# A change to a kernel

A Trainium2 kernel in raw Bass. Each change is traced through the code before it is run; then its result is given, and at the end why.

## The inputs

From the reference program:

~~~python
D_MODEL = 1024
BATCH = 1
SEQ = 512
DEPTH = 2
ATT_HEADS = 8
ATT_KV_GROUPS = 2
ATT_HPG = ATT_HEADS // ATT_KV_GROUPS
HEAD_DIM = 64
D_ATT = ATT_HEADS * HEAD_DIM
D_KV = ATT_KV_GROUPS * HEAD_DIM
N_BRANCH = 3
CMP_LEN = 32
CMP_STRIDE = 16
CMP_HIDDEN = 256
SLC_BLOCK = 64
SLC_TOPN = 16
WINDOW = 512
Q_BLOCK = 128
SEL_FORCE = 1.0e4
REL_BUCKETS = 32
REL_MAX_DIST = 128
GMLP_GROUPS = 4
GMLP_GROUP_DIM = 64
D_GMLP = GMLP_GROUPS * GMLP_GROUP_DIM
GMLP_CHUNK = 128
SSM_HEADS = 4
SSM_HEAD_DIM = 64
D_SSM = SSM_HEADS * SSM_HEAD_DIM
SSM_GROUPS = 2
SSM_STATE = 128
SSM_CONV = 4
SSM_CHUNK = 256
D_XBC = D_SSM + 2 * SSM_GROUPS * SSM_STATE
D_MIX = D_ATT + D_GMLP + D_SSM
D_ATT_IN = D_ATT + 6 * D_KV + ATT_HEADS * N_BRANCH
D_GMLP_IN = 2 * D_GMLP
D_SSM_IN = D_SSM + D_XBC + SSM_HEADS
D_IN = D_ATT_IN + D_GMLP_IN + D_SSM_IN
D_FF = 2816
N_SUB = 3
ALPHA = (2 * DEPTH) ** 0.25
BETA = (8 * DEPTH) ** -0.25
LN_EPS = 1e-5
_first_inputs = first_inputs
D_MIX_2 = D_MODEL
def setup_inputs(seed=0):
    out = dict(first_inputs(seed))
    for name, value in second_inputs(seed + 1).items():
        if name != "x":
            out[name + "_2"] = value
    return out
def setup_inputs(seed=0):
    import zlib
    import numpy as np
    out = dict(_drawn_inputs(seed))
    spreads = {}
    factors = {'dn_norm_g_2': 5.558, 'sc_norm_g_2': 3.063, 'norm2_g_2': 2.956, 'final_norm_g_2': 2.863}
    for name, (base, spread) in spreads.items():
        noise = np.random.default_rng([zlib.crc32(name.encode()), seed]).standard_normal(out[name].shape)
        drawn = base * np.exp(spread * noise) if base else spread * noise
        out[name] = __import__('jax').numpy.asarray(drawn.astype(out[name].dtype))
    for name, factor in factors.items():
        out[name] = (out[name] * factor).astype(out[name].dtype)
    return out
~~~

## The kernel

This version passes the check below. Parts that the changes do not touch are left out, as marked.

~~~python
import math
from collections import namedtuple
from contextlib import ExitStack, contextmanager
import numpy as np
import concourse.bass as bass
from concourse import mybir
F32 = mybir.dt.float32
F32R = mybir.dt.float32r
ALU = mybir.AluOpType
ACT = mybir.ActivationFunctionType
AX = mybir.AxisListType
P = 128
# ... lines 13 to 15 left out
DT = D // P
# ... lines 17 to 22 left out
HEADS, GROUPS, HD = 8, 2, 64
HPG = HEADS // GROUPS
KV = GROUPS * HD
N_BRANCH = 3
# ... lines 27 to 44 left out
DH, DHD, DCONV = 4, 128, 4
# ... lines 46 to 122 left out
    for _ in range(n):
# ... lines 124 to 337 left out
class Ada:
    def __init__(self, M, I, columns, finished):
        self.columns, self.finished = columns, finished
        self.M, self.I, self.pieces = M, I, len(columns) * (DT // ADA_K)
# ... lines 342 to 373 left out
    def places(self):
        at, out = 0, []
        for part, l, s in self.finished:
            out.append((part, l, s, at))
            at += 16 if part == "shift" else 8
        return out, at
    def finish_dve(self, dve, S):
# ... lines 381 to 383 left out
        for part, l, s, at in self.places()[0]:
            shift, scale, gate = (self.sums[:, 24 * s + 8 * w:24 * s + 8 * (w + 1)] for w in range(3))
            bias = [M.columns[:, l, 24 * s + 8 * w:24 * s + 8 * (w + 1)] for w in range(3)]
            first, second = M.mod[:, at:at + 8], M.mod[:, at + 8:at + 16]
# ... lines 388 to 409 left out
    def store(self, sp, S):
        sp.wait_ge(S.mod_copied, 1)
        for part, l, s, at in self.places()[0]:
            w, n = (slice(0, 2), 16) if part == "shift" else (slice(2, 3), 8)
            sp.dma_start(self.M.mod_dram[l, s, w].rearrange("w (d n) -> (w d) n", n=P),
                         self.M.mod_rows[at:at + n, :]).then_inc(S.mod_stored, 16)
# ... lines 416 to 437 left out
        sb = tensors(nc, memory, tag + "_")
# ... lines 439 to 718 left out
        sb = tensors(nc, memory, tag + "_")
# ... lines 720 to 742 left out
def ffn(nc, M, I, tag, w_gate, w_up, w_down, boundary, mine, ahead=None, ada=None, residual=None, hid=None, carried=True):
# ... lines 744 to 746 left out
    with ExitStack() as memory, stage(nc, tag, signals, mine) as (block, S):
        sb, sr = tensors(nc, memory, tag + "_"), rounded(nc, memory, tag + "_")
# ... lines 749 to 790 left out
        if ada:
            @block.gpsimd
            def _(pool):
                for n in range(ada.pieces):
# ... lines 795 to 798 left out
        ada_at = [f * ada.pieces // ada_last for f in range(ada_last + 1)] if ada else None
# ... lines 800 to 930 left out
def load_chunk(sp, M, landed, pieces, c):
    slot = M.raw[:, c % 2].rearrange("p (k n) -> p k n", k=DT)
    for cols, src in pieces[c]:
        sp.dma_start(slot[:, :, cols], src).then_inc(landed[c % 2], 16)
def chunks_ahead(nc, M, tag, pieces):
    first = lambda M: M.raw[:, 0].rearrange("p (k n) -> p k n", k=DT)[:, :, 0:P]
    return Ahead(nc, tag, lambda sp, landed: [load_chunk(sp, M, landed, pieces, c) for c in range(2)], first=first, count=16 * len(pieces[0]))
class Chunks:
    WIDTH = 256
    FIRST = [slice(0, HALF), slice(HALF, DT)]
    def __init__(self, nc, memory, tag, M, pieces, landed):
        self.M, self.pieces, self.landed = M, pieces, landed
        self.raw = M.raw[:].rearrange("p s (k n) -> p s k n", k=DT)
        self.high, self.low = (rounded(nc, memory, tag + "_")(name, 2, DT, self.WIDTH) for name in ("w_high", "w_low"))
        self.width = [max(cols.stop for cols, _ in p) for p in pieces]
        self.landings = [16 * sum(len(pieces[j]) for j in range(c % 2, c + 1, 2)) for c in range(len(pieces))]
    def load_all(self, sp, S, first, ahead):
        for c in range(first, len(self.pieces)):
# ... lines 949 to 952 left out
            load_chunk(sp, self.M, self.landed, self.pieces, c)
        if ahead is not None:
            sp.wait_ge(S.w_split, len(self.pieces) - 1)
# ... lines 956 to 976 left out
def project(nc, M, I, tag, chunks, tiles, others=(), mine=None, ahead=None, dve_steps=None, act_steps=None, residual=None, pe_steps=None,
            banks=8, more="", last_others=(), late_others=(), taps=(), residual_from=1):
    last_tile = [max(n for n, t in enumerate(tiles) if t[0] == c) for c in range(len(chunks))]
    engine_of = [t[3] for t in tiles]
# ... lines 981 to 984 left out
    with ExitStack() as memory, stage(nc, tag, signals, mine) as (block, S):
# ... lines 986 to 1013 left out
        def _(pe):
            for n, (c, cols, i, _, _) in enumerate(tiles):
                if pe_steps and n in pe_steps:
                    pe_steps[n](pe, S)
                if c and tiles[n - 1][0] != c:
# ... lines 1019 to 1035 left out
        def _(act):
            W.first_high(act, S)
            W.round_high(act, S, 1)
            for n, (c, _, i, engine, evacuate) in enumerate(tiles):
# ... lines 1040 to 1048 left out
        def _(dve):
# ... lines 1050 to 1052 left out
            for n, (c, _, i, engine, evacuate) in enumerate(tiles):
# ... lines 1054 to 1074 left out
EARLY, LATE = [0, 12, 4, 5, 1], [9, 10, 11, 2, 3, 6, 7, 8]
# ... lines 1076 to 1078 left out
def mixer1_tiles(A, order):
# ... lines 1080 to 1088 left out
                    tensor=half.tensor, offset=half.offset + parity,
                    ap=[list(half.ap[0]), [2, CMP_LEN // 2], [CMP_STRIDE, N_CMP]]))
            return ins
        return evacuate
    def copy_to(dst):
        return lambda dve, ps, i: dve.tensor_copy(dst, ps[:, 0:dst.shape[-1]])
    def act_tile(dst, a, n):
        return lambda act, ps, i: act.copy(dst[:, i, a:a + n], ps[:, 0:n])
    tiles = [(a // 2, cols(P * (a % 2), P), None, "act", q_tile(a)) for a in range(HPG)]
    tiles += [(2 + j, cols(P * g, P), None, "dve", blocks(j, g)) for j in range(2) for g in range(GROUPS)]
    tiles += [(4, cols(P, KV), None, "act", lambda act, ps, i: act.copy(A.vT[:, 0, :], ps))]
    tiles += [(4, cols(0, P), None, "dve", copy_to(A.ksT[:]))]
    tiles += [(5, cols(P, KV), None, "act", lambda act, ps, i: act.copy(A.vT[:, 1, :], ps))]
    tiles += [(5, cols(0, P), None, "dve", copy_to(A.kwT[:]))]
    tiles += [(6 + half, cols(0, 256), i, "act", act_tile(A.uv, 256 * half, 256))
              for half in range(2) for i in range(TT)]
    tiles += [(8, cols(P * c, P), None, "act", lambda act, ps, i, c=c: act.copy(A.zT[:, c, :], ps)) for c in range(D_SSM // P)]
    tiles += [(9 + c // 2, cols(P * (c % 2), P), None, "dve", copy_to(A.raw[:, c, SCONV - 1:])) for c in range(XT)]
    tiles += [(12, cols(0, n_gates + SH), None, "act", lambda act, ps, i: act.copy(A.gates_dtT, ps[0:n_gates + SH, :]))]
    return [(order.index(c), *rest) for chunk in order for c, *rest in tiles if c == chunk]
def mixer1_project(nc, M, A, I, l, mine, ahead, residual):
    others = [(A.ws[:], I.gmlp_ws[l].rearrange("g t s -> t g s"))]
    others += [(A.cmp_pos[:, j, :], I.cmp_pe[l, j].rearrange("(m r) d -> (r d) m", r=2)) for j in range(2)]
    others += [(A.cmp_w2[:, j, :, g, :], I.cmp_w2[l, j].rearrange("(m p) d -> p m d", p=P))
               for j in range(2) for g in range(GROUPS)]
    others += [(A.cmp_b[HD * j:HD * (j + 1), :], I.cmp_b1[l, j].partition_broadcast(HD)) for j in range(2)]
    others += [(A.d_skip[HD * (h % 2):HD * (h % 2 + 1), h // 2:h // 2 + 1], I.ssm_d[l, h:h + 1].partition_broadcast(HD)) for h in range(SH)]
    others += [(A.norm_g[:], I.ssm_norm_g[l].rearrange("(g p) -> p g", p=P)),
               (A.conv_w[:], I.ssm_conv_w[l].rearrange("j (c p) -> p j c", p=P)),
               (A.conv_b[:], I.ssm_conv_b[l].rearrange("(c p) -> p c", p=P)),
               (A.ws_b[:], I.gmlp_bs[l].rearrange("g p -> p g"))]
    others += [(dst[:], vector[l].partition_broadcast(P)) for dst, vector in (
        (A.dt_bias, I.ssm_dt_bias), (A.a_log, I.ssm_a_log),
        (A.ln_g, I.gmlp_ln_g), (A.ln_b, I.gmlp_ln_b))]
    tiles, n_gates = mixer1_tiles(A, EARLY), HEADS * N_BRANCH
    n_gate = [n for n, t in enumerate(tiles) if t[0] == EARLY.index(12)][0]
    turned = M.ps[:, 7, 0:TT * (n_gates + SH)].rearrange("p (i n) -> p i n", i=TT)
    def turn_gates(pe, S):
        pe.wait_ge(S.act_evacuated, n_gate + 1)
        for i in range(TT):
            mm = pe.transpose(turned[:, i, :], A.gates_dtT[:, i * P:(i + 1) * P], M.ident[0:n_gates + SH, 0:n_gates + SH])
        mm.then_inc(S.gates_turned, 1)
    def gates(act, S):
        act.wait_ge(S.gates_turned, 1)
        act.activation(A.gates[:], turned[:, :, 0:n_gates], ACT.Sigmoid)
        act.copy(A.dt[:], turned[:, :, n_gates:])
    n_values = [min(n for n, t in enumerate(tiles) if t[0] == EARLY.index(c)) for c in (4, 5)]
    by_act = lambda n: sum(t[3] == "act" for t in tiles[:n + 1])
    def turn_values(b):
        def step(pe, S):
            pe.wait_ge(S.act_evacuated, by_act(n_values[b]))
            for i in range(TT):
                mm = pe.transpose(M.ps[:, 2 + b, i * P:(i + 1) * P], A.vT[:, b, i * P:(i + 1) * P], M.ident[:])
            mm.then_inc(S.values_turned, 1)
        return step
    def values(b):
        def step(act, S):
            act.wait_ge(S.values_turned, b + 1)
            act.copy((A.vs, A.vw)[b][:].rearrange("p i n -> p (i n)"), M.ps[:, 2 + b, :])
        return step
    project(nc, M, I, f"proj1_{l}", mixer1_part(I.w_in[l], EARLY), tiles, others=others, mine=mine, ahead=ahead,
            residual=residual, banks=7, more=" gates_turned values_turned",
            pe_steps={n_gate + 2: turn_gates, n_values[0] + 2: turn_values(0), n_values[1] + 2: turn_values(1)},
            act_steps={n_gate + 2: gates, n_values[0] + 2: values(0), n_values[1] + 2: values(1)},
            last_others=[(M.bias[:], M.bias_dram, ahead.landed[2])], residual_from=0)
PAIRS = CMP_LEN // 2
def compression_load(sp, M, landed, cmp_w1, n):
    slot = M.raw[:, n % 2].rearrange("p (m n) -> p m n", m=PAIRS // 2)
    src = cmp_w1[n % 2].rearrange("(m p) n -> p m n", p=P)[:, PAIRS // 2 * (n // 2):PAIRS // 2 * (n // 2 + 1), :]
    sp.dma_start(slot, src).then_inc(landed[n % 2], 16)
def compression_ahead(nc, M, tag, cmp_w1):
    return Ahead(nc, tag, lambda sp, landed: [compression_load(sp, M, landed, cmp_w1, n) for n in range(2)])
PIECES = 4
def dense_plan(tiles, room):
    pieces = []
    for n, t in enumerate(tiles):
        wide = t[2] is None
        step = 2 if wide else 4
        pieces += [((n, k, k + step), step * (0.68 if wide else 0.36)) for k in range(0, DT, step)]
    scale, plan, spent, given, at = sum(cost for _, cost in pieces) / sum(room), [], 0.0, 0.0, 0
# ... lines 1169 to 1175 stand in the diff
        plan.append(here)
    plan[-1] += [piece for piece, _ in pieces[at:]]
    return plan
def mixer1_attend(nc, M, A, I, l, mine, ahead):
# ... lines 1180 to 1186 stand in the diff
    last_tile = [max(n for n, t in enumerate(tiles) if t[0] == c) for c in range(len(chunks))]
    engine_of = [t[3] for t in tiles]
    def evacuated(n):
        return engine_of[:n + 1].count(engine_of[n])
    signals = ("scores biased shifted probs turned first_copied second_copied pv weights weights_turned weights_copied summed mixed norm_chain product act_evacuated dve_evacuated "
               "cleared conv_chain convolved dt_chain dt_size dt_exp dt_plus dt_ln first_high first_split "
               "placed half_used v_gelu v_chain var_ready root_ready sums_col ws_turned" + SPLIT_SIGNALS)
    with ExitStack() as memory, stage(nc, f"attn_{l}", signals, mine) as (block, S):
        sb = tensors(nc, memory, f"attn_{l}_")
        W = Chunks(nc, memory, f"attn_{l}", M, chunks, mine.landed)
        first_tile = [min(n for n, t in enumerate(tiles) if t[0] == c) for c in range(len(chunks))]
        split_count = lambda c: 1 + PIECES * (c - 1)
        turned, top, shift = sb("turned", 2, GROUPS, T), sb("top", 4, GROUPS), sb("shift", 4, GROUPS)
        sums, denom = sb("sums", 4, GROUPS, 2), sb("denom", 4, 2, GROUPS)
        weights = sb("weights", 2, 2, P)
        done = {"act": S.act_evacuated, "dve": S.dve_evacuated}
        tile_of = lambda m: pairs[m // 2]
        keys = lambda m: (tile_of(m)[0] + 1) * P
        prob_rows = sb("probs", 6, T)
        probs = lambda m, g: prob_rows[:, 2 * (m % 3) + g, 0:keys(m)]
        acc = A.silz[:].rearrange("p i n -> p (i n)").rearrange("p (r t) -> p r t", t=T)
        first_silz = min(n for n, t in enumerate(tiles) if t[0] == LATE.index(8))
        last_uv = first_silz - 1
        xbc = A.raw[:, :, SCONV - 1:]
        @block.sync
        def _(sp):
            for c in range(2, len(chunks)):
                if c == 2:
                    sp.wait_ge(S.first_split, DT)
                else:
                    sp.wait_ge(S.w_split, split_count(c - 2))
                load_chunk(sp, M, mine.landed, chunks, c)
            sp.wait_ge(S.w_split, split_count(len(chunks) - 1))
            ahead.load(sp)
            sp.wait_ge(S.half_used, 1)
            for n in range(2, 4):
                compression_load(sp, M, ahead.landed, I.cmp_w1[l], n)
        @block.tensor
        def _(pe):
            def scores(m):
                i, a = tile_of(m)
                kT = (A.ksT, A.kwT)[m % 2]
                if m >= 1:
                    pe.wait_ge(S.biased, m)
                for g in range(GROUPS):
                    rows = slice(HD * g, HD * (g + 1))
                    mm = pe.matmul(M.ps[:, g, 0:keys(m)], A.qT[rows, a, i * P:(i + 1) * P], kT[rows, 0:keys(m)], start=True, stop=True)
                mm.then_inc(S.scores, 1)
            def turn(m):
                i, a = tile_of(m)
                pe.wait_ge(S.probs, m + 1)
                if m >= 1:
                    pe.wait_ge(S.first_copied, m)
                    pe.wait_ge(S.second_copied, m)
                for g in range(GROUPS):
                    for j in range(i + 1):
                        mm = pe.transpose(M.ps[:, 2 + g, j * P:(j + 1) * P], probs(m, g)[:, j * P:(j + 1) * P], M.ident[:])
                    mm.then_inc(S.turned, 1)
            def values(m):
                i, a = tile_of(m)
                p, b = m // 2, m % 2
                v = (A.vs, A.vw)[b]
                pe.wait_ge(S.first_copied, m + 1)
                pe.wait_ge(S.second_copied, m + 1)
                if b == 0 and p >= 2:
                    pe.wait_ge(S.mixed, p - 1)
                for j in range(i + 1):
                    for g in range(GROUPS):
                        mm = pe.matmul(M.ps[HD * g:HD * (g + 1), 4 + p % 2, P * b:P * (b + 1)], v[:, j, HD * g:HD * (g + 1)],
                                       turned[:, b, g, j * P:(j + 1) * P], start=(j == 0), stop=(j == i), skip_group_check=True)
                mm.then_inc(S.pv, 1)
            def turn_weights(p):
                pe.wait_ge(S.weights, p + 1)
                for b in range(2):
                    mm = pe.transpose(M.ps[:, 4 + p % 2, P * (2 + b):P * (3 + b)],
                                      weights[:, p % 2, b, :], M.ident[:])
                mm.then_inc(S.weights_turned, 1)
            def dense(half):
                for n, begin, end in (plan[half] if half < 2 * N else []):
                    c, cols, i, _, _ = tiles[n]
                    if begin == 0 and n and tiles[n - 1][0] != c:
                        pe.wait_ge(S.w_split, split_count(c))
                    if begin == 0 and n >= 2:
                        pe.wait_ge(done[engine_of[n - 2]], evacuated(n - 2))
                    for k in range(begin, end):
                        if n == 0:
                            pe.wait_ge(S.first_split, k + 1)
                        w = W.parts(c, k, cols)
                        if i is None:
                            mm = product(pe, M.ps[:, 6 + n % 2, :], w, (M.h_high[:, k, :], M.h_low[:, k, :]), k == 0, k == DT - 1)
                        else:
                            tokens = slice(i * P, (i + 1) * P)
                            mm = product(pe, M.ps[:, 6 + n % 2, 0:cols.stop - cols.start],
                                         (M.h_high[:, k, tokens], M.h_low[:, k, tokens]), w, k == 0, k == DT - 1)
                    if end == DT:
                        mm.then_inc(S.product, 1)
            def first_compression(pairs):
                if 0 in pairs:
                    last = max(n for n in range(len(tiles)) if n % 2 == 0)
                    pe.wait_ge(done[engine_of[last]], evacuated(last))
                    pe.wait_ge(S.placed, 2)
                    for j in range(2):
                        pe.wait_ge(ahead.landed[j], 16)
                for q in pairs:
                    mm = compression_products(pe, M, A, 0, q)
                if PAIRS // 2 - 1 in pairs:
                    mm.then_inc(S.half_used, 1)
            def sums_col():
                pe.wait_ge(S.biased, 2 * N)
                tri = M.tri[:, 3 * P:]
                pe.matmul(M.ps[:, 0, 0:TT * SH], tri[:, 0:P], A.a[:].rearrange("p i h -> p (i h)"), start=True, stop=False,
                          skip_group_check=True)
                for j in range(TT - 1):
                    n = TT - 1 - j
                    mm = pe.matmul(M.ps[:, 0, SH * (j + 1):SH * TT].rearrange("p (i h) -> p i h", i=n), M.ones[:],
                                   A.a[:, j, :].unsqueeze(1).to_broadcast([P, n, SH]), start=False, stop=(n == 1), skip_group_check=True)
                mm.then_inc(S.sums_col, 1)
            def turn_ws():
# ... lines 1305 to 1313 stand in the diff
                if p < N:
                    scores(2 * p + 1)
                if p == N:
                    first_compression(range(PAIRS // 4, PAIRS // 2))
# ... lines 1318 to 1324 stand in the diff
                    sums_col()
                    turn_ws()
                if p >= 1:
                    values(2 * p - 1)
                    turn_weights(p - 1)
        def evacuate(engine, e, half):
            for n in (ended(half - 1) if 1 <= half <= 2 * N else []):
                if engine_of[n] == engine:
                    e.wait_ge(S.product, n + 1)
                    if n == first_silz:
                        e.wait_ge(S.convolved, XT)
                    tiles[n][4](e, M.ps[:, 6 + n % 2, :], tiles[n][2]).then_inc(done[engine], 1)
        def next_pieces(half):
            due = []
            for c in range(2, len(chunks)):
                begin = half_of[last_tile[c - 2]] + 1
                end = max(begin, start_of[first_tile[c]] - 1)
                due += [(c, q) for q in range(PIECES) if min(begin + q, end) == half]
            return due
        def piece(c, q):
            ks, cols = slice(q * DT // PIECES, (q + 1) * DT // PIECES), slice(0, W.width[c])
            return tuple(w[:, c % 2, ks, cols] for w in (W.high, W.low, W.raw))
        @block.scalar
        def _(act):
            def exps(m):
                p, b = m // 2, m % 2
                act.wait_ge(S.shifted, m + 1)
                for g in range(GROUPS):
                    ins = act.activation(probs(m, g), probs(m, g), ACT.Exp, bias=shift[:, m % 4, g:g + 1],
                                         accum_out=sums[:, p % 4, g, b:b + 1])
                ins.then_inc(S.probs, 1)
            def copy(m):
                act.wait_ge(S.turned, 2 * m + 1)
                if m >= 2:
                    act.wait_ge(S.pv, m - 1)
                act.copy(turned[:, m % 2, 0, 0:keys(m)], M.ps[:, 2, 0:keys(m)]).then_inc(S.first_copied, 1)
            def copy_weights(p):
                act.wait_ge(S.weights_turned, p + 1)
                act.copy(weights[:, p % 2].rearrange("p b n -> p (b n)"), M.ps[:, 4 + p % 2, 2 * P:]).then_inc(S.weights_copied, 1)
            def dense(half):
                evacuate("act", act, half)
                for c, q in next_pieces(half):
                    high, _, raw = piece(c, q)
                    act.wait_ge(S.product, last_tile[c - 2] + 1)
                    act.wait_ge(W.landed[c % 2], W.landings[c])
                    act.copy(high, raw).then_inc(S.w_high, 1)
            act.wait_ge(W.landed[0], W.landings[0])
            for k in range(DT):
                act.copy(W.high[:, 0, k], W.raw[:, 0, k]).then_inc(S.first_high, 1)
            for p in range(N + 1):
                for b in range(2):
                    if p < N:
                        exps(2 * p + b)
                    if p >= 1:
                        copy(2 * p - 2 + b)
                    if p >= 2 and b == 0:
                        copy_weights(p - 2)
                    if p == 0 and b == 0:
                        W.round_high(act, S, 1)
                    if p == 1 and b == 0:
                        act.activation(A.a_neg[:], A.a_log[:], ACT.Exp)
                        act.wait_ge(S.dt_size, 1)
                        act.activation(A.dt_e[:], A.dt_e[:], ACT.Exp, scale=-1.0).then_inc(S.dt_exp, 1)
                    if p == 2 and b == 0:
                        act.wait_ge(S.dt_plus, 1)
                        act.activation(A.dt_ln[:], A.dt_u[:], ACT.Ln).then_inc(S.dt_ln, 1)
                    dense(2 * p + b)
                    if p == N - 2 and b == 1:
                        act.wait_ge(S.act_evacuated, evacuated(last_uv))
                        act.activation(A.uv[:, :, D_GMLP:], A.uv[:, :, D_GMLP:], ACT.Gelu_apprx_tanh).then_inc(S.v_gelu, 1)
                        act.activation(A.uv[:, :, 0:D_GMLP], A.uv[:, :, 0:D_GMLP], ACT.Gelu_apprx_tanh)
                    if p == N - 1 and b == 1:
                        act.wait_ge(S.var_ready, 1)
                        act.activation(A.rstd[:], A.rstd[:], ACT.Sqrt).then_inc(S.root_ready, 1)
                        act.wait_ge(S.convolved, XT)
                    if p == N:
                        for c in ((0, 1), (2, 2 + SG, 3, 3 + SG))[b]:
                            act.activation(xbc[:, c, :], xbc[:, c, :], ACT.Silu, bias=A.conv_b[:, c:c + 1])
            copy_weights(N - 1)
            act.wait_ge(S.act_evacuated, engine_of.count("act"))
            act.activation(A.silz[:], A.silz[:], ACT.Silu)
        @block.vector
        def _(dve):
            def biased(m):
# ... lines 1409 to 1412 left out
                dve.wait_ge(S.scores, m + 1)
# ... lines 1414 to 1426 left out
            def weigh(p):
                i, a = pairs[p]
# ... lines 1429 to 1440 left out
            def combine(p):
                i, a = pairs[p]
# ... lines 1443 to 1448 left out
            def dense(half):
                evacuate("dve", dve, half)
                for c, q in next_pieces(half):
                    high, low, raw = piece(c, q)
                    dve.wait_ge(S.w_high, split_count(c) - PIECES + q + 1)
                    low_part(dve, low, raw, high).then_inc(S.w_split, 1)
# ... lines 1455 to 1509 left out
            for p in range(N + 2):
                for b in range(2):
                    if p == N - 1 and b == 0:
                        statistics()
                    if p == N and b == 0:
# ... lines 1515 to 1517 left out
                    if p < N:
                        biased(2 * p + b)
                    if 1 <= p <= N:
                        copy(2 * p - 2 + b)
                    if 1 <= p <= N and b == 0:
                        weigh(p - 1)
                    if p == N - 1 and b == 0:
                        aggregates()
                    if p == N and b == 0:
# ... lines 1527 to 1547 left out
                    dense(2 * p + b)
                if p >= 2:
                    combine(p - 2)
                if p == N:
# ... lines 1552 to 1561 left out
def mixer1_rest(nc, M, A, I, l, mine, ahead):
# ... lines 1563 to 1567 left out
    with ExitStack() as memory, stage(
            nc, f"rest_{l}", "spatial gated local_turned local_high local_low half_used "
            "pre_ready hidden h_turned h_copied keys_ready keys_copied x_turned x_copied rows clamped decay cb weighted "
            "y_ready y_read y_gated squared sums_ready var_ready root_ready recip_ready roots_turned ssd_ready ssd_high scores added "
# ... lines 1572 to 1596 left out
        def _(pe):
# ... lines 1598 to 1629 left out
            def scores(i):
                if i:
                    pe.wait_ge(S.added, i)
                else:
                    pe.wait_ge(S.keys_copied, 1)
                    pe.wait_ge(S.local_low, 2)
                for a in range(HPG):
                    for g in range(GROUPS):
                        rows = slice(HD * g, HD * (g + 1))
                        mm = pe.matmul(M.ps[:, (3, 1)[g], N_CMP * a:N_CMP * (a + 1)],
                                       A.qT[rows, a, i * P:(i + 1) * P], kcT[rows, :], start=True, stop=True)
                mm.then_inc(S.scores, 1)
# ... lines 1642 to 1718 left out
            scores(0)
# ... lines 1720 to 1722 left out
            scores(1)
# ... lines 1724 to 1727 left out
            scores(2)
# ... lines 1729 to 1732 left out
            scores(3)
# ... lines 1734 to 1749 left out
        def _(act):
            def decays(g, k):
                at, n = starts[k], T - k * P
                for h in range(hpg * g, hpg * (g + 1)):
                    col = SH * k + h
                    act.wait_ge(S.rows, h + 1)
                    bank, out = M.ps[:, 4 + h % 2, k * P:T], decay[:, h, at:at + n]
# ... lines 1757 to 1759 left out
                for h in range(hpg * g, hpg * (g + 1)):
                    act.wait_ge(S.clamped, hpg * (TT * g + k) + h % hpg + 1)
                    act.activation(decay[:, h, at:at + P], decay[:, h, at:at + P], ACT.Exp, scale=-1.0).then_inc(S.decay, 1)
# ... lines 1763 to 1814 left out
        def _(dve):
            link = chain(dve, S.chain)
            spread = lambda ap: ap.unsqueeze(2).to_broadcast([P, HEADS, N_CMP])
            def weigh(g, k):
                n, w, at = TT * g + k, T - k * P, starts[k]
                heads = decay[:, hpg * g:hpg * (g + 1), at:at + w]
# ... lines 1821 to 1824 left out
            def probabilities(i):
                s, d = score_c[:, i], denom_c[:, i, :]
                dve.wait_ge(S.scores, i + 1)
# ... lines 1828 to 1967 left out
        sb, sr = tensors(nc, memory, tag + "_"), rounded(nc, memory, tag + "_")
# ... lines 1969 to 2085 left out
def mixer2_project(nc, M, A, I, l, mine, ahead):
# ... lines 2087 to 2092 left out
    tiles = [(u // 2, cols(P * (u % 2), P), None, ("act", "dve")[u % 2], copy(("act", "dve")[u % 2], A.raw[:, u, DCONV - 1:]))
             for u in range(U)]
    tiles += [(6, cols(0, 2 * DH), None, "dve", lambda dve, ps, i: dve.tensor_copy(A.baT[0:2 * DH], ps[0:2 * DH, :]))]
    tiles += [(7 + half, cols(0, 256), i, "act", silu(half)) for half in range(2) for i in range(TT)]
# ... lines 2097 to 2213 left out
    project(nc, M, I, f"proj2_{l}", mixer2_chunks(I.w_in_2[l]), tiles, taps=taps, others=others, late_others=late_others, mine=mine, ahead=ahead,
# ... lines 2215 to 2224 left out
def mixer2_delta(nc, M, A, I, l, mine, ahead):
# ... lines 2226 to 2230 left out
    with ExitStack() as memory, stage(nc, f"delta_{l}", "sums chain gains gain_exp g_rows diff decay rows_exp q_scaled kk qk "
# ... lines 2232 to 2268 left out
        def _(pe):
            def dense(*numbers):
                for n in numbers:
                    e = sequence[n]
                    if n >= 2:
                        pe.wait_ge(done(sequence[n - 2]), evacuated(sequence[n - 2]))
                    if n == 1:
                        pe.wait_ge(S.gains, 1)
                    if e >= GATED:
                        pe.wait_ge(S.squared, e - GATED + 1)
                        for i in range(TT):
                            mm = pe.matmul(tile_bank(n)[:, i:i + 1], A.sq[:, i * P:(i + 1) * P], M.ones[:, 0:1], start=True, stop=True)
                    else:
                        pe.wait_ge(S.w_split, e + 1)
                        for k in range(DT):
                            mm = product(pe, tile_bank(n), (w_high[:, e % 2, k, :], w_low[:, e % 2, k, :]),
                                         (M.h_high[:, k, :], M.h_low[:, k, :]), k == 0, k == DT - 1)
                    mm.then_inc(S.product, 1)
# ... lines 2287 to 2293 left out
            for i in range(TT):
# ... lines 2295 to 2322 left out
                dense(i)
# ... lines 2324 to 2365 left out
            for u in range(UNITS + 1):
                if u < UNITS:
                    first_product(u)
                if u % 2 and 4 + u // 2 < final:
                    dense(4 + u // 2)
# ... lines 2371 to 2376 left out
            dense(final)
# ... lines 2378 to 2802 left out
~~~

## The check

Each version is built for the chip and then run in the instruction-level simulator with its race detector on. The run must end, and the outputs must be finite and agree with the reference within bounds. A version can fail by a data race, a semaphore race, a deadlock, NaN or inf, wrong values, a read of memory that it has not written, or a refusal by the build. The simulator fills memory that was never written with NaN and refuses most reads of bytes that still belong to an earlier tile. The race detector takes semaphore waits and drains, with what follows from them, as order. Queue order serves between TensorE's matmuls and transposes, except in the row-tile case below; on another engine it does not order a compute instruction's write after an earlier compute instruction's read, whatever the distance. It also counts as data races, when nothing orders them, two engines on one PSUM bank and 32-partition quadrant, reads included; two matmuls from different row tiles of one tiling mode into one bank and quadrant; and two Pool instructions in which different Q7 cores both read or both write the same 16 partitions, the cores being counted from each operand's start partition. A wait on an engine's compute instruction covers its earlier compute instructions. Most reads of SBUF or PSUM bytes last written under another tensor's name are refused, padding included.

## Change 1, to the kernel above

~~~diff
--- before.py
+++ after.py
@@ -1169,7 +1169,7 @@
     for r in room:
         given += r * scale
         here = []
-        while at < len(pieces) and spent + pieces[at][1] / 2 <= given:
+        while r and at < len(pieces) and spent + pieces[at][1] / 2 <= given and (pieces[at][0][0] - 2, DT) not in [(n, end) for n, _, end in here]:
             spent += pieces[at][1]
             here.append(pieces[at][0])
             at += 1
@@ -1180,7 +1180,7 @@
     chunks, tiles = mixer1_part(I.w_in[l], LATE), mixer1_tiles(A, LATE)
     pairs = [(i, a) for i in range(TT) for a in range(HPG)]
     N = len(pairs)
-    plan = dense_plan(tiles, [10.0 - 1.2 * (i + 1) for i, _ in pairs for b in range(2)])
+    plan = dense_plan(tiles, [room for i, _ in pairs for room in (20.0 - 2.4 * (i + 1), 0.0)])
     half_of = {n: half for half, here in enumerate(plan) for n, _, end in here if end == DT}
     start_of = {n: half for half, here in enumerate(plan) for n, begin, _ in here if begin == 0}
     ended = lambda half: [n for n, _, end in plan[half] if end == DT]
@@ -1305,9 +1305,8 @@
                 for g in range(GG):
                     mm = pe.transpose(M.ps[:, 1, g * P:(g + 1) * P], A.ws[:, g, :], M.ident[:])
                 mm.then_inc(S.ws_turned, 1)
+            scores(0)
             for p in range(N + 1):
-                if p < N:
-                    scores(2 * p)
                 if p >= 1:
                     turn(2 * p - 2)
                 dense(2 * p)
@@ -1318,7 +1317,8 @@
                 if p >= 1:
                     values(2 * p - 2)
                     turn(2 * p - 1)
-                dense(2 * p + 1)
+                if p + 1 < N:
+                    scores(2 * p + 2)
                 if p == N - 1:
                     first_compression(range(PAIRS // 4))
                 if p == N:
~~~

### Trace

1. The diff, hunk by hunk.
 - `dense_plan`: the `while` gains `r and` (no pieces in a zero-room half) and a ban on a piece of tile n in a half where tile n-2 ends. It touches `plan`, `half_of`, `start_of` and `ended`.
 - Room list: each pair gives (20 - 2.4(i+1), 0.0) instead of two equal rooms.
 - PE loop: `scores(0)` is hoisted and `scores(2 * p)` leaves the loop top (banks 0 and 1, semaphores `biased` and `scores`).
 - `dense(2 * p + 1)` goes, and `scores(2 * p + 2)` takes its place, before `values(2p-1)` and `turn_weights(p-1)`.

2. Is a piece ever planned in an odd half, where PE no longer runs it? `plan[-1] +=` feeds half 31. N = 16 and there are 20 tiles: 0-9 wide, 10-17 narrow, 18-19 wide. Wide gives 4 pieces of 1.36, narrow 2 of 1.44: 64 pieces, cost 88.32. Room is 4(17.6+15.2+12.8+10.4) = 224, scale 0.3943. Pieces placed by the end of p0..p7: 5, 10, 15, 20, 25, 29, 34, 38. p8 adds 38-41 (tile 10 whole) and p9 42-44. p10 takes 45-47; piece 48 (tile 14) fits by cost but is banned, since tile 12 ended here. p11 takes 48-51, p12 52-54, p13 55-57, p14 58-60. p15 has 88.32 and takes 61-63 (the last test is 87.64). Half 31 stays empty, so no work is lost.

3. Can PE wait in `dense` for an evacuation that comes later? `evacuate` serves `ended(half - 1)`, so tiles ended in 2p are evacuated in half 2p+1, before `dense(2p+2)` is needed. In the same half it would hang, as both engines need `scores(2p+1)` first; the ban prevents that. Tile 4 starts at half 6 and tile 2 ended at 4; tile 15 starts at 22 and 13 ended at 20; tile 19 starts at 28 and 17 ended at 26. Half 2p+1 on ACT needs `shifted`, `turned` 2(2p-1)+1 and `pv` 2p-2; the PE instructions behind them, `scores(2p+1)` for `shifted` included, are all issued before `dense(2p+2)`. Closed.

4. Are weight splits ready? `begin = half_of[last_tile[c - 2]] + 1`. Chunk: begin, start: c2: 3, 6; c3: 7, 8; c4: 9, 12; c5: 13, 16; c6: 17, 22; c7: 21, 26. With end = start-1 every piece is due before its start, in chunk order; c3 puts all four in half 7. ACT's `S.product, last_tile[c - 2] + 1` is met by then. Closed by `min(begin + q, end)`.

5. Early pieces: `dense(0)` now needs `first_split` 8 (formerly three pieces, so 6), and tile 2 needs chunk 1's `w_split` in half 2. ACT's `first_high` loop is wholly before its p loop and `round_high` is in half 0. The DVE lines raising `first_split` are left out, so that part stays open.

6. Does `scores(2p+2)` hang before `values(2p-1)`? It waits `biased` 2p+2, from DVE half 2p+1. There `biased(2p+1)` stands before `copy(2p-1)`, and `values(2p-1)` waits `second_copied` 2p, which that copy supplies. So `values(2p-1)` already had to come after `biased(2p+1)`; the new wait needs nothing later. For p=0, `scores(2)` waits `biased` 2, after `scores(1)`. At p=14 `scores(30)` issues, at p=15 `scores(31)`; the sequence is 0..31 unbroken.

7. Does the earlier score loosen a reuse? Banks 0/1: the `biased` wait covers the DVE read of the last scores. Probability slot (2p+2)%3 belonged to 2p-1; `turn(2p-1)` is still before `scores(2p+2)`, so DVE's wait on `scores` covers the read. `turned[0]` for copy 2p was read by `values(2p-2)`, before both `scores(2p+2)` and `turn(2p)`. `weights[p%2]` was read by `turn_weights(p-2)`, one iteration earlier. Banks 4/5 keep `mixed`. Different row tiles go to different banks, since g selects both rows and bank; the Trainium skill's PSUM page makes two row tiles in one bank the hazard.

8. Banks 6/7: tile n+2 starts only after tile n's evacuation. At p3 tiles 3 and 4 end in banks 7 and 6; tile 5 waits for 3. At the end tile 18 ends in half 28, tile 19 in 30, evacuated in 29 and 31. `first_compression` waits for tile 18, available from ACT half 29.

9. Tile 18 formerly ended in half 29 (82.2 against 82.17 at half 28), so ACT's `S.convolved, XT` wait moves from half 30 to 29, ahead of `v_gelu`, on which the statistics may depend. If convolutions ran on DVE after `statistics()`, this could hang. Their tiles 0-5 end by half 8, no later than before; the call lines are left out. No printed line shows a hang. `last_uv` (tile 17) ends at 26, evacuated 27, before half 29's gelu.

10. No printed fault survives. The riskiest new access is `biased(2p+2)` overwriting the slot of 2p-1, closed by `turn(2p-1)` preceding `scores(2p+2)`. The remaining doubt is the unseen DVE placement of the first splits and convolutions, which would show as a deadlock. The forecast is a pass.

Verdict before the run: it passes the check (chance of passing: 81 in 100).

### Result

The version passed the check. It also gave the right result on a Trainium2 chip.

## Why change 1 passed

A near version deadlocked:

~~~text
DeadlockException: Deadlock detected!
simulate(): machine quiescent with 41 timeline(s) still parked — deadlock:
  core 0 I-3672: parked on SemWait { wait: SyncWait { sync_type: semaphore, id: 254, ant_name: Some("attn_0_w_split"), wait_mode: sem_ge_imm, wait_value: Some(25), wait_reg: None }, receive_overhead_ns: 0 }
  core 0 I-4355: parked on SemWait { wait: SyncWait { sync_type: semaphore, id: 231, ant_name: Some("attn_0_act_evacuated"), wait_mode: sem_ge_imm, wait_value: Some(3), wait_reg: None }, receive_overhead_ns: 29 }
~~~

From that version to this one:

~~~diff
--- before.py
+++ after.py
@@ -1170,5 +1170,5 @@
         given += r * scale
         here = []
-        while at < len(pieces) and spent + pieces[at][1] / 2 <= given:
+        while r and at < len(pieces) and spent + pieces[at][1] / 2 <= given and (pieces[at][0][0] - 2, DT) not in [(n, end) for n, _, end in here]:
             spent += pieces[at][1]
             here.append(pieces[at][0])
~~~

The danger is a tile that starts in the same half in which the tile two before it ends, since both use bank 6 + n % 2. PE then waits `done[engine_of[n - 2]]` inside `dense(2p)`. ACT evacuates only `ended(half - 1)`, in half 2p+1, after `exps(2p+1)`, and that needs `scores(2p+1)`, which PE issues after `dense(2p)`. The circle follows from the code.

With the merged rooms this happens once. Half 20 has a budget of about 66.87. Pieces 45 to 47 end tile 12 (at 45) and bring the cost to 65.92. Piece 48, tile 14's first, tests 66.64 and fits. The clause `(pieces[at][0][0] - 2, DT) not in ...` refuses it, and tile 14 starts in half 22.

`r and` is its partner. Without it piece 48 would fall into half 21, whose `dense(2 * p + 1)` PE no longer runs (not run).

The near version lacks both conditions. Its message parks I-4355 on `act_evacuated` 3. Tiles 10, 11 and 12 are the first three ACT tiles, so this is likely PE at tile 14. I-3672 on `w_split` 25 is `split_count(7)`, likely the sync queue before `ahead.load`, a consequence.

The trace in hindsight. The forecast was right. Step 2 decided it by placing piece 48, and step 3 by showing that the same half would hang. Recounted, the plan, the chunk begins and starts and the evacuation halves agree. Step 10 names a probability slot as the riskiest access, although the near version broke at the ban that steps 2 and 3 had already closed.

Steps 5 and 9 left doubts on unprinted DVE lines: who raises `first_split`, and whether the earlier `S.convolved` wait, now in half 29, could hang ahead of `v_gelu`. The pass settles both for the simulator, and the right result on the chip shows that run completing too.

To carry over. When work from two halves of a software pipeline is merged into one, place every piece by hand. Check that none waits for an evacuation which the other engine reaches only after later work from the waiting queue, and that none lands in a half that no longer runs.
